# A change to a kernel

A Trainium2 kernel in Tile for eight cores. Each change is traced through the code before it is run; then its result is given, and at the end why.

## The reference

~~~python
import jax, jax.numpy as jnp
from jax import lax
import numpy as np
D_MODEL = 2048
BATCH = 1
SEQ = 256
DEPTH = 1
POOL_WIDTH = D_MODEL // 2
POOL_WINDOWS = (2, 4, 8, 16)
POOL_GROUP = POOL_WIDTH // len(POOL_WINDOWS)
LRU_WIDTH = D_MODEL // 2
LRU_HEADS = 8
LRU_HEAD_DIM = LRU_WIDTH // LRU_HEADS
CONV_WIDTH = 4
LRU_C = 8.0
MIX_WIDTH = POOL_WIDTH + LRU_WIDTH
IN_PROJ_WIDTH = POOL_WIDTH + 2 * LRU_WIDTH
PEER_HEADS = 8
PEER_N_KEYS = 128
PEER_N_EXPERTS = PEER_N_KEYS * PEER_N_KEYS
PEER_D_KEY = 256
PEER_HALF = PEER_D_KEY // 2
PEER_TOPK = 16
PEER_CHUNK = 128
EPS = 1e-6
kernel_name = "hybrid_pool_rglru_peer_block"
def rmsnorm(x, g):
    xf = x.astype(jnp.float32)
    y = xf * lax.rsqrt(jnp.mean(xf * xf, axis=-1, keepdims=True) + EPS)
    return (y * g.astype(jnp.float32)).astype(x.dtype)
def pool_mixer(u, pool_w, pool_b, pool_scale):
    B, S, _ = u.shape
    uf = u.astype(jnp.float32).reshape(B, S, len(POOL_WINDOWS), POOL_GROUP)
    csum = jnp.cumsum(uf, axis=1)
    pos = jnp.arange(1, S + 1, dtype=jnp.float32)[None, :, None]
    outs = []
    for g, w in enumerate(POOL_WINDOWS):
        c = csum[:, :, g]
        c_prev = jnp.pad(c, ((0, 0), (w, 0), (0, 0)))[:, :S]
        mean = (c - c_prev) / jnp.minimum(pos, float(w))
        outs.append(mean - uf[:, :, g])
    d = jnp.stack(outs, axis=2).astype(u.dtype)
    y = jnp.einsum('bsgi,gij->bsgj', d, pool_w) + pool_b
    return y.reshape(B, S, POOL_WIDTH) * pool_scale
def _lru_combine(left, right):
    a1, b1 = left
    a2, b2 = right
    return a1 * a2, a2 * b1 + b2
def rg_lru_mixer(xb, gate, conv_w, conv_b, gate_a_w, gate_a_b, gate_x_w, gate_x_b, lru_lambda):
    B, S, _ = xb.shape
    xp = jnp.pad(xb, ((0, 0), (CONV_WIDTH - 1, 0), (0, 0)))
    xc = conv_b + xp[:, 0:S] * conv_w[0]
    for k in range(1, CONV_WIDTH):
        xc = xc + xp[:, k:k + S] * conv_w[k]
    xh = xc.reshape(B, S, LRU_HEADS, LRU_HEAD_DIM)
    r = jax.nn.sigmoid(jnp.einsum('bshi,hij->bshj', xh, gate_a_w) + gate_a_b).reshape(B, S, LRU_WIDTH)
    i = jax.nn.sigmoid(jnp.einsum('bshi,hij->bshj', xh, gate_x_w) + gate_x_b).reshape(B, S, LRU_WIDTH)
    log_a = (LRU_C * r.astype(jnp.float32)) * jax.nn.log_sigmoid(lru_lambda.astype(jnp.float32))
    a = jnp.exp(log_a)
    mult = jnp.sqrt(-jnp.expm1(2.0 * log_a))
    b = mult * (i * xc).astype(jnp.float32)
    _, h = lax.associative_scan(_lru_combine, (a, b), axis=1)
    return h.astype(xb.dtype) * jax.nn.gelu(gate)
def peer_ffn(z, peer_wq, keys1, keys2, peer_u, peer_v):
    B, S, D = z.shape
    zt = z.reshape(-1, PEER_CHUNK, D)
    k1 = keys1.astype(jnp.float32)
    k2 = keys2.astype(jnp.float32)
    def chunk(zc):
        q = (zc @ peer_wq).astype(jnp.float32).reshape(PEER_CHUNK, PEER_HEADS, 2, PEER_HALF)
        s1 = jnp.einsum('chd,hkd->chk', q[:, :, 0], k1)
        s2 = jnp.einsum('chd,hkd->chk', q[:, :, 1], k2)
        v1, i1 = lax.top_k(s1, PEER_TOPK)
        v2, i2 = lax.top_k(s2, PEER_TOPK)
        cand = (v1[..., :, None] + v2[..., None, :]).reshape(PEER_CHUNK, PEER_HEADS, PEER_TOPK * PEER_TOPK)
        cand_idx = (i1[..., :, None] * PEER_N_KEYS + i2[..., None, :]).reshape(PEER_CHUNK, PEER_HEADS, PEER_TOPK * PEER_TOPK)
        top_s, top_pos = lax.top_k(cand, PEER_TOPK)
        expert = jnp.take_along_axis(cand_idx, top_pos, axis=-1)
        gate = jax.nn.softmax(top_s, axis=-1)
        u = jnp.take(peer_u, expert, axis=0)
        act = jax.nn.gelu(jnp.einsum('chkd,cd->chk', u, zc))
        v = jnp.take(peer_v, expert, axis=0)
        w = (gate * act.astype(jnp.float32)).astype(zc.dtype)
        return jnp.einsum('chk,chkd->cd', w, v).astype(zc.dtype)
    return lax.map(chunk, zt).reshape(B, S, D)
def setup_float32(seed: int = 0) -> dict:
    key = jax.random.key(0)
    ks = jax.random.split(key, 24)
    L = DEPTH
    f32 = jnp.float32
    def nrm(k, shape, scale):
        return jax.random.normal(k, shape, f32) * scale
    a0 = jax.random.uniform(ks[12], (L, LRU_WIDTH), f32, 0.9, 0.999) ** (1.0 / LRU_C)
    lru_lambda = jnp.log(a0) - jnp.log1p(-a0)
    return {
        "x": nrm(ks[0], (BATCH, SEQ, D_MODEL), 1.0),
        "norm1_g": 1.0 + nrm(ks[1], (L, D_MODEL), 0.02),
        "w_in": nrm(ks[2], (L, D_MODEL, IN_PROJ_WIDTH), D_MODEL ** -0.5),
        "pool_w": nrm(ks[3], (L, len(POOL_WINDOWS), POOL_GROUP, POOL_GROUP), POOL_GROUP ** -0.5),
        "pool_b": nrm(ks[4], (L, len(POOL_WINDOWS), POOL_GROUP), 0.01),
        "pool_scale": 1.0 + nrm(ks[5], (L, POOL_WIDTH), 0.02),
        "conv_w": nrm(ks[6], (L, CONV_WIDTH, LRU_WIDTH), CONV_WIDTH ** -0.5),
        "conv_b": nrm(ks[7], (L, LRU_WIDTH), 0.01),
        "gate_a_w": nrm(ks[8], (L, LRU_HEADS, LRU_HEAD_DIM, LRU_HEAD_DIM), LRU_HEAD_DIM ** -0.5),
        "gate_a_b": nrm(ks[9], (L, LRU_HEADS, LRU_HEAD_DIM), 0.01),
        "gate_x_w": nrm(ks[10], (L, LRU_HEADS, LRU_HEAD_DIM, LRU_HEAD_DIM), LRU_HEAD_DIM ** -0.5),
        "gate_x_b": nrm(ks[11], (L, LRU_HEADS, LRU_HEAD_DIM), 0.01),
        "lru_lambda": lru_lambda,
        "w_out": nrm(ks[13], (L, MIX_WIDTH, D_MODEL), MIX_WIDTH ** -0.5),
        "norm2_g": 1.0 + nrm(ks[14], (L, D_MODEL), 0.02),
        "peer_wq": nrm(ks[15], (L, D_MODEL, PEER_HEADS * PEER_D_KEY), D_MODEL ** -0.5),
        "peer_keys1": nrm(ks[16], (L, PEER_HEADS, PEER_N_KEYS, PEER_HALF), PEER_HALF ** -0.5),
        "peer_keys2": nrm(ks[17], (L, PEER_HEADS, PEER_N_KEYS, PEER_HALF), PEER_HALF ** -0.5),
        "peer_u": nrm(ks[18], (L, PEER_N_EXPERTS, D_MODEL), D_MODEL ** -0.5),
        "peer_v": nrm(ks[19], (L, PEER_N_EXPERTS, D_MODEL), PEER_HEADS ** -0.5),
        "norm_f_g": 1.0 + nrm(ks[20], (D_MODEL,), 0.02),
    }
def reference_float32(x, norm1_g, w_in, pool_w, pool_b, pool_scale, conv_w, conv_b, gate_a_w, gate_a_b,
              gate_x_w, gate_x_b, lru_lambda, w_out, norm2_g, peer_wq, peer_keys1, peer_keys2,
              peer_u, peer_v, norm_f_g):
    h = x
    for l in range(DEPTH):
        z = rmsnorm(h, norm1_g[l])
        proj = z @ w_in[l]
        u_pool = proj[..., :POOL_WIDTH]
        x_lru = proj[..., POOL_WIDTH:POOL_WIDTH + LRU_WIDTH]
        g_lru = proj[..., POOL_WIDTH + LRU_WIDTH:]
        y_pool = pool_mixer(u_pool, pool_w[l], pool_b[l], pool_scale[l])
        y_lru = rg_lru_mixer(x_lru, g_lru, conv_w[l], conv_b[l], gate_a_w[l], gate_a_b[l],
                             gate_x_w[l], gate_x_b[l], lru_lambda[l])
        y = jnp.concatenate([y_pool, y_lru], axis=-1)
        h = h + y @ w_out[l]
        h = h + peer_ffn(rmsnorm(h, norm2_g[l]), peer_wq[l], peer_keys1[l], peer_keys2[l],
                         peer_u[l], peer_v[l])
    return rmsnorm(h, norm_f_g)
_drawn_inputs = setup_float32
def setup_float32(seed=0):
    import zlib
    import numpy as np
    out = dict(_drawn_inputs(seed))
    spreads = {}
    factors = {'pool_b': 4.14,
     'pool_scale': 2.853,
     'gate_a_b': 64.0,
     'gate_x_b': 64.0,
     'norm_f_g': 8.265,
     'conv_b': 4.642,
     'norm2_g': 4.314}
    for name, (base, spread) in spreads.items():
        noise = np.random.default_rng([zlib.crc32(name.encode()), seed]).standard_normal(out[name].shape)
        drawn = base * np.exp(spread * noise) if base else spread * noise
        out[name] = __import__('jax').numpy.asarray(drawn.astype(out[name].dtype))
    for name, factor in factors.items():
        out[name] = (out[name] * factor).astype(out[name].dtype)
    return out
def setup_inputs():
    return {k: jnp.asarray(v).astype(jnp.bfloat16) for k, v in setup_float32(0).items()}
def reference(**inputs):
    out = reference_float32(**{k: v.astype(jnp.float32) for k, v in inputs.items()})
    return jax.tree.map(lambda v: v.astype(jnp.bfloat16), out)
~~~

## The kernel

This version passes the check below. Parts that the changes do not touch are left out, as marked.

~~~python
import concourse.bass as bass
from concourse import mybir
from concourse.kernels.custom_comms.operand import DstId, remote_transfer
from concourse.replica_groups import get_hbm_peer
BF = mybir.dt.bfloat16
F32 = mybir.dt.float32
U16 = mybir.dt.uint16
U32 = mybir.dt.uint32
ALU = mybir.AluOpType
ACTF = mybir.ActivationFunctionType
AX = mybir.AxisListType
RANK = ("core_a", "core_b", "hbm")
GROUPS = [list(range(8))]
EPS = 1e-6
NEG = -3.0e38
def input_shard_spec():
    return {
        "x": (None, None, "hbm"),
        "norm1_g": (None, "hbm"),
        "w_in": (None, "hbm", None),
        "pool_w": (None, ("core_a", "core_b"), None, "hbm"),
        "pool_b": (None, ("core_a", "core_b"), "hbm"),
# ... lines 23 to 31 left out
        "peer_wq": (None, None, RANK),
        "peer_keys1": (None, RANK, None, None),
        "peer_keys2": (None, RANK, None, None),
        "peer_u": (None, RANK, None),
    }
def allgather(cc, sem, out, in_, pattern, sizes=None):
    inc = cc.remote_dma_broadcast_einops(out, in_, remote_sem=sem, repeat=pattern, sizes=sizes)
    cc.wait_inc(sem, inc, acquire=[out])
def pair_send(tc, cc, sem, dst, src):
    for arm in tc.SwitchCoreId([mybir.EngineType.Pool], n=128):
        peer = get_hbm_peer(arm.pa)
        cc.remote_dma_fused([
            remote_transfer(dst_ids=[DstId(rid=peer.peer_routing_id, pnc=peer.peer_pid)],
                            dma_engine_mask=peer.peer_dma_mask, remote_sem=sem.sem, src=src, dst=dst)
        ])
    cc.wait_inc(sem, 16, acquire=[dst])
def alltoall(cc, sem, out, in_, pattern, sizes=None):
    inc = cc.remote_dma_broadcast_einops(out, in_, remote_sem=sem, rearrange=pattern, sizes=sizes)
    cc.wait_inc(sem, inc, acquire=[out])
def kernel(tc, ins, outs):
    nc = tc.nc
    ET = mybir.EngineType
    with (
        tc.tile_pool(name="sb", bufs=1) as sb,
        tc.tile_pool(name="ps", bufs=1, space=bass.MemoryType.PSUM) as ps,
    ):
        pid = nc.partition_id()
        with tc.manual_schedule(engines={ET.PE, ET.Activation, ET.DVE, ET.Pool, ET.SP}):
            body(tc, nc, sb, ps, pid, ins, outs)
def body(tc, nc, sb, ps, pid, ins, outs):
    V, S, T, G = nc.vector, nc.scalar, nc.tensor, nc.gpsimd
    def tile(shape, dt, name, tag=None, bufs=None):
        return sb.tile(shape, dt, name=name, tag=tag or name, bufs=bufs)
    def ps_t(shape, dt, name):
        return ps.tile(shape, dt, name=name, tag="T", bufs=2)
    def ps_m(shape, dt, name):
        return ps.tile(shape, dt, name=name, tag="M", bufs=2)
    def ps_a(shape, dt, name):
        return ps.tile(shape, dt, name=name, tag="A", bufs=4)
    def after(inst, mark):
        tc.add_manual_dep(inst, mark.name,
                          mybir.DependencyInfo(mybir.DependencyClass.Sync, mybir.DependencyReason.DATA),
                          reason="paced load")
    marks = tile([128, 4], F32, "marks")
    quad = pid // 2
    side = pid % 2
    other = 1 - side
    x_d = ins["x"][0]
    x = tile([128, 2, 1024], BF, "x", "slotT7")
    for a in range(2):
        nc.sync.dma_start(out=x[:, a], in_=x_d[a * 128 : (a + 1) * 128, :])
    pr1 = tile([8, 128], BF, "pr1")
    pr2 = tile([6, 128], BF, "pr2")
    pr4 = tile([4, 128], BF, "pr4")
    pr3 = tile([32, 128], BF, "pr3")
    S.dma_start(out=pr1[:], in_=ins["norm1_g"][0].rearrange("(k p) -> k p", p=128))
    S.dma_start(out=pr2[0:4], in_=ins["conv_w"][0])
    S.dma_start(out=pr2[4:5], in_=ins["conv_b"][:, :])
    S.dma_start(out=pr2[5:6], in_=ins["lru_lambda"][:, :])
# ... lines 91 to 93 left out
    G.affine_select(out=idf[:], in_=idf[:], compare_op=ALU.not_equal, fill=1.0, base=0,
                    pattern=[[-1, 128]], channel_multiplier=1)
    V.tensor_copy(out=idb[:], in_=idf[:])
    yall = tile([128, 2, 8, 256], BF, "yall", "slotX")
    rx_s = tile([128, 2], F32, "rx_s")
    rx_l = tile([128, 256], F32, "rx_l", "slotT4")
    rx_g = tile([128, 256], BF, "rx_g", "slotT5")
    rx_p = tile([128, 2, 256], BF, "rx_p", "slotT6")
    block_y = tc.collective(replica_groups=GROUPS, sems=6, stream="y",
                            shared_outs=[yall[:], rx_s[:], rx_l[:], rx_g[:], rx_p[:]])
    cc_y = block_y.__enter__()
    wtab = tile([128, 8], F32, "wtab")
    for g in range(4):
        G.memset(wtab[:, 2 * g : 2 * g + 2], float(2 << g))
    wcol = tile([128, 1], F32, "wcol")
    L = tile([128, 13, 256], F32, "L", "slotL")
    val, pm = L[:, 9:11], L[:, 11:13]
    tpos, P = tile([128, 17], F32, "tpos"), tile([128, 2, 256], BF, "P")
    G.iota(tpos[:], pattern=[[1, 17]], base=1, channel_multiplier=0, allow_small_or_imprecise_dtypes=True)
    G.tensor_copy(out=wcol[:], in_=wtab[:, bass.ds(pid, 1)])
    G.iota(val, pattern=[[-128, 2], [1, 256]], base=0, channel_multiplier=-1, allow_small_or_imprecise_dtypes=True)
    V.tensor_scalar(out=tpos[:], in0=tpos[:], scalar1=wcol[:], scalar2=None, op0=ALU.min)
    V.reciprocal(out=tpos[:], in_=tpos[:])
    rw = tpos[:, 16:17]
    V.tensor_scalar(out=tpos[:, 0:16], in0=tpos[:, 0:16], scalar1=wcol[:], scalar2=None, op0=ALU.mult)
    wis = [tile([128, 8, 512], BF, "wi0", "slotB0"), tile([128, 8, 256], BF, "wi1", "slotB1")]
    wi_d = ins["w_in"][0].rearrange("(k p) c -> p k c", p=128)
    gw = tile([128, 2, 128], BF, "gw")
    pw = tile([128, 2, 128], BF, "pw")
    for k in range(0, 8, 4):
        nc.sync.dma_start(out=wis[0][:, k : k + 4, 0:256], in_=wi_d[:, k : k + 4, bass.ds(quad * 256 + 1024, 256)])
    nc.sync.dma_start(out=wis[0][:, :, 256:512], in_=wi_d[:, :, bass.ds(quad * 256 + 2048, 256)])
    nc.sync.dma_start(out=pr4[0:1], in_=ins["gate_a_b"][0])
    nc.sync.dma_start(out=pr4[1:2], in_=ins["gate_x_b"][0])
    nc.sync.dma_start(out=pr4[2:3], in_=ins["pool_b"][0])
    nc.sync.dma_start(out=pr4[3:4], in_=ins["pool_scale"][:, :])
    nc.sync.dma_start(out=wis[1][:], in_=wi_d[:, :, bass.ds(quad * 256, 256)])
    nc.sync.dma_start(out=gw[:, 0], in_=ins["gate_a_w"][0, 0])
    nc.sync.dma_start(out=gw[:, 1], in_=ins["gate_x_w"][0, 0])
    nc.sync.dma_start(out=pw[:], in_=ins["pool_w"][0, 0].rearrange("(i p) j -> p i j", p=128))
    u_d = ins["peer_u"][0]
    u_st = {}
    def load_u(j, mark=None):
        jp, i = divmod(j, 2)
        if i == 0:
            tag = {3: "slotB0", 4: "slotB1", 7: "slotX"}.get(jp, "slotU")
            u_st[jp] = tile([128, 2, 2048], BF, f"u{jp}", tag, 3 if tag == "slotU" else None)
        d = nc.sync.dma_start(out=u_st[jp][:, i], in_=u_d[j * 128 : (j + 1) * 128, :])
        if mark is not None:
            after(d.ins, mark)
    wo = tile([128, 16, 256], BF, "wo", "slotO")
    wo_d = ins["w_out"][0].rearrange("(k p) c -> p k c", p=128)
    x_own = tile([128, 2, 256], BF, "x_own")
    nc.sync.dma_start(out=pr3[0:16], in_=ins["norm2_g"][0].rearrange("(k p) -> k p", p=128))
    nc.sync.dma_start(out=pr3[16:32], in_=ins["norm_f_g"][:].rearrange("(k p) -> k p", p=128))
    nhalf = tile([128, 2], F32, "nhalf")
    G.memset(nhalf[:], -0.5)
    onesf = tile([128, 128], F32, "onesf")
    G.memset(onesf[:], 1.0)
    onesb = tile([128, 128], BF, "onesb")
    G.memset(onesb[:], 1.0)
    epsc = tile([128, 1], F32, "epsc")
    G.memset(epsc[:], EPS)
    def rstd(out, ss_ap):
        S.activation(out=out, in_=ss_ap, func=ACTF.Sqrt, scale=1.0 / 2048, bias=epsc[:])
        V.reciprocal(out=out, in_=out)
    def warm(n, name):
        w = ps_m([128, 128], F32, name)
        for _ in range(n):
            T.matmul(w[:], lhsT=idb[:], rhs=idb[:], start=True, stop=True)
    pc = tile([128, 64], F32, "pc")
    g1c, g2c, gfc = pc[:, 0:16], pc[:, 32:48], pc[:, 48:64]
    cw = [pc[:, 16 + i : 17 + i] for i in range(4)]
    cb, lam, gab, gxb, pb, psc = (pc[:, 20 + i : 21 + i] for i in range(6))
    warm(18, "w0")
    p1 = ps_m([128, 8], BF, "p1")
    T.transpose(p1[:], pr1[:], idb[0:8, 0:8])
    V.tensor_copy(out=pc[:, 0:8], in_=p1[:])
    xg = tile([128, 8, 256], BF, "xg", "slotH", 1)
    ss = tile([128, 2], F32, "ss")
    r1 = tile([128, 2], F32, "r1")
    junk = tile([128, 2, 1024], BF, "junk", "slotO2")
    col = tile([128, 13], F32, "col")
    ab, ey, w1, lw, dd, ls = (col[:, i : i + 1] for i in range(6))
    ls4, nls4, hga, hgx = (col[:, 6 + i : 7 + i] for i in range(4))
    pbs = col[:, 12:13]
    pn = L[:, 7:9]
    G.tensor_scalar(out=pm, in0=val, scalar1=wcol[:], scalar2=rw, op0=ALU.is_lt, op1=ALU.mult)
    for a in range(2):
        S.activation(out=junk[:, a], in_=x[:, a], func=ACTF.Square, accum_out=ss[:, a : a + 1])
    pair_send(tc, cc_y, cc_y.sems[2], rx_s[:], ss[:])
    for a in range(2):
        tp = ps_t([128, 8, 128], BF, f"xT{a}")
        for k in range(8):
            T.transpose(tp[:, k], x[:, a, k * 128 : (k + 1) * 128], idb[:])
        kv = 8 if a == 0 else 5
        V.tensor_tensor(out=xg[:, 0:kv, a * 128 : (a + 1) * 128], in0=tp[:, 0:kv],
                        in1=pc[:, 0:kv].unsqueeze(2).to_broadcast([128, kv, 128]), op=ALU.mult)
        for k in range(kv, 8):
            S.activation(out=xg[:, k, a * 128 : (a + 1) * 128], in_=tp[:, k], func=ACTF.Copy, scale=pc[:, k : k + 1])
    p2 = ps_m([128, 6], BF, "p2")
    T.transpose(p2[:], pr2[:], idb[0:6, 0:6])
    warm(10, "w1")
    V.tensor_copy(out=pc[:, 16:22], in_=p2[:])
    V.tensor_scalar(out=ab, in0=lam, scalar1=-1.0, scalar2=None, op0=ALU.mult)
    V.tensor_tensor(out=ab, in0=ab, in1=lam, op=ALU.min)
    S.activation(out=ey, in_=ab, func=ACTF.Exp)
    V.tensor_scalar(out=w1, in0=ey, scalar1=1.0, scalar2=None, op0=ALU.add)
    S.activation(out=lw, in_=w1, func=ACTF.Ln)
    G.tensor_tensor(out=r1[:], in0=ss[:], in1=rx_s[:], op=ALU.add)
    G.tensor_scalar(out=r1[:], in0=r1[:], scalar1=1.0 / 2048, scalar2=EPS, op0=ALU.mult, op1=ALU.add)
    G.tensor_tensor(out=r1[:], in0=r1[:], in1=nhalf[:], op=ALU.pow)
    dgs = []
    for a in range(2):
        dg = tile([128, 128], F32, f"dg{a}")
        V.tensor_scalar(out=dg[:], in0=idf[:], scalar1=r1[:, a : a + 1], scalar2=None, op0=ALU.mult)
        dgs.append(dg)
    G.tensor_scalar(out=pn, in0=val, scalar1=0.0, scalar2=None, op0=ALU.is_ge)
    keys = tile([128, 2, 128], BF, "keys")
    lru_ps = ps_a([128, 2, 256], F32, "lru_ps")
    rb_ps = ps_m([128, 256], F32, "rb_ps")
    gat_ps = ps_a([128, 2, 256], F32, "gat_ps")
    wo_parts = [wo_d[:, 8:16], wo_d[:, 0:8]]
    def in_mm(dst, c0, i):
        for k in range(8):
            m = T.matmul(dst[:, i], lhsT=wis[0][:, k, bass.ds((other, side)[i] * 128 + c0, 128)], rhs=xg[:, k],
                         start=k == 0, stop=k == 7)
        return m
    m = in_mm(lru_ps, 0, 0)
    pay_l = tile([128, 256], F32, "pay_l", "slotT3")
    S.copy(out=pay_l[:], in_=lru_ps[:, 0])
    pair_send(tc, cc_y, cc_y.sems[3], rx_l[:], pay_l[:])
    d = nc.sync.dma_start(out=wo[:, 8:16], in_=wo_parts[0])
    after(d.ins, m.ins)
    p4 = ps_m([128, 4], BF, "p4")
    T.transpose(p4[:], pr4[:], idb[0:4, 0:4])
    in_mm(lru_ps, 0, 1)
    for a in range(2):
        T.matmul(rb_ps[:, a * 128 : (a + 1) * 128], lhsT=onesf[:], rhs=dgs[a][:], start=True, stop=True)
    rb1 = tile([128, 256], F32, "rb1")
    S.copy(out=rb1[:], in_=rb_ps[:])
    S.activation(out=col[:, 10:11], in_=w1, func=ACTF.Tanh)
    m = in_mm(gat_ps, 256, 0)
    pay_g = tile([128, 256], BF, "pay_g", "slotT2")
    S.copy(out=pay_g[:], in_=gat_ps[:, 0])
    in_mm(gat_ps, 256, 1)
    xpad = tile([128, 3 + 256], F32, "xpad")
    V.memset(xpad[:, 0:3], 0.0)
    xc, ta, tx, aa, tn, a2, hs, gg, gs = (L[:, i] for i in range(9))
    d = nc.sync.dma_start(out=wo[:, 0:8], in_=wo_parts[1])
    after(d.ins, m.ins)
    G.tensor_tensor(out=pm, in0=pm, in1=pn, op=ALU.mult)
    pair_send(tc, cc_y, cc_y.sems[4], rx_g[:], pay_g[:])
    G.tensor_tensor(out=pm[:, 0, 0:16], in0=pm[:, 0, 0:16], in1=tpos[:, 0:16], op=ALU.mult)
    G.tensor_scalar(out=pn, in0=val, scalar1=0.0, scalar2=-1.0, op0=ALU.is_equal, op1=ALU.mult)
    V.tensor_copy(out=pc[:, 22:26], in_=p4[:])
    V.tensor_scalar(out=dd, in0=w1, scalar1=-1.0, scalar2=1e-30, op0=ALU.add, op1=ALU.add)
    V.reciprocal(out=dd, in_=dd)
    V.scalar_tensor_tensor(out=lw, in0=lw, scalar=1e-30, in1=dd, op0=ALU.add, op1=ALU.mult)
    V.tensor_tensor(out=lw, in0=lw, in1=ey, op=ALU.mult)
    V.tensor_scalar(out=ls, in0=lam, scalar1=0.0, scalar2=None, op0=ALU.min)
    V.tensor_tensor(out=ls, in0=ls, in1=lw, op=ALU.subtract)
    V.tensor_scalar(out=hga, in0=gab, scalar1=0.5, scalar2=None, op0=ALU.mult)
    V.tensor_scalar(out=hgx, in0=gxb, scalar1=0.5, scalar2=None, op0=ALU.mult)
    V.tensor_scalar(out=ls4, in0=ls, scalar1=4.0, scalar2=None, op0=ALU.mult)
    V.tensor_scalar(out=nls4, in0=ls, scalar1=-4.0, scalar2=None, op0=ALU.mult)
    V.tensor_tensor(out=pbs, in0=pb, in1=psc, op=ALU.mult)
    G.tensor_tensor(out=P[:], in0=pm, in1=pn, op=ALU.add)
    V.tensor_tensor(out=xpad[:, 3:], in0=lru_ps[:, 1], in1=rx_l[:], op=ALU.add)
    V.tensor_tensor(out=xpad[:, 3:], in0=xpad[:, 3:], in1=rb1[:], op=ALU.mult)
    up_ps = [ps_a([128, 256], F32, f"up_ps{a}") for a in range(2)]
    pay_p = tile([128, 2, 256], BF, "pay_p", "slotT1")
    for a in range(2):
        for k in range(8):
            m = T.matmul(up_ps[a][:], lhsT=xg[:, k, a * 128 : (a + 1) * 128], rhs=wis[1][:, k], start=k == 0, stop=k == 7)
        if a == 0:
            load_u(0, m.ins)
        S.activation(out=pay_p[:, a], in_=up_ps[a][:], func=ACTF.Copy, scale=r1[:, a : a + 1])
    pair_send(tc, cc_y, cc_y.sems[5], rx_p[:], pay_p[:])
    load_u(1)
    nc.sync.dma_start(out=keys[:, 0], in_=ins["peer_keys1"][0, 0])
    nc.sync.dma_start(out=keys[:, 1], in_=ins["peer_keys2"][0, 0])
    for j in range(2, 3):
        load_u(j)
    G.tensor_copy(out=x_own[:], in_=x[:, :, bass.ds(quad * 256, 256)])
    V.tensor_scalar(out=xc, in0=xpad[:, 0:256], scalar1=cw[0], scalar2=cb, op0=ALU.mult, op1=ALU.add)
    for k in range(1, 4):
        V.scalar_tensor_tensor(out=xc, in0=xpad[:, k : k + 256], scalar=cw[k], in1=xc, op0=ALU.mult, op1=ALU.add)
    V.tensor_tensor(out=gg, in0=gat_ps[:, 1], in1=rx_g[:], op=ALU.add)
    V.tensor_tensor(out=gg, in0=gg, in1=rb1[:], op=ALU.mult)
    V.tensor_tensor(out=gs, in0=gg, in1=gg, op=ALU.mult)
    V.tensor_scalar(out=gs, in0=gs, scalar1=0.7978845608028654 * 0.044715, scalar2=0.7978845608028654,
                    op0=ALU.mult, op1=ALU.add)
    V.tensor_tensor(out=gs, in0=gs, in1=gg, op=ALU.mult)
    xcb = tile([128, 256], BF, "xcb")
    S.copy(out=xcb[:], in_=xc)
    ga_ps = ps_m([128, 256], F32, "ga_ps")
    T.matmul(ga_ps[:], lhsT=gw[:, 0], rhs=xcb[:], start=True, stop=True)
    gx_ps = ps_m([128, 256], F32, "gx_ps")
    T.matmul(gx_ps[:], lhsT=gw[:, 1], rhs=xcb[:], start=True, stop=True)
    S.activation(out=ta, in_=ga_ps[:], func=ACTF.Tanh, scale=0.5, bias=hga)
    S.activation(out=aa, in_=ta, func=ACTF.Exp, scale=ls4, bias=ls4)
    S.activation(out=tn, in_=ta, func=ACTF.Tanh, scale=nls4, bias=nls4)
    S.activation(out=tx, in_=gx_ps[:], func=ACTF.Tanh, scale=0.5, bias=hgx)
    S.activation(out=gs, in_=gs, func=ACTF.Tanh)
    V.tensor_tensor(out=a2, in0=aa, in1=aa, op=ALU.mult)
    V.scalar_tensor_tensor(out=tn, in0=a2, scalar=1.0, in1=tn, op0=ALU.add, op1=ALU.mult)
    S.activation(out=tn, in_=tn, func=ACTF.Sqrt)
    V.scalar_tensor_tensor(out=tx, in0=tx, scalar=1.0, in1=xc, op0=ALU.add, op1=ALU.mult)
    V.scalar_tensor_tensor(out=gg, in0=gs, scalar=1.0, in1=gg, op0=ALU.add, op1=ALU.mult)
    us = tile([128, 2, 256], BF, "us")
    for a in range(2):
        V.scalar_tensor_tensor(out=us[:, a], in0=up_ps[a][:], scalar=r1[:, a : a + 1], in1=rx_p[:, a],
                               op0=ALU.mult, op1=ALU.add)
    dps = ps_m([128, 2, 256], F32, "dps")
    for i in range(2):
        for a in range(2):
            T.matmul(dps[:, i], lhsT=us[:, a, i * 128 : (i + 1) * 128], rhs=P[:, a], start=a == 0, stop=a == 1)
    dT = tile([128, 2, 256], BF, "dT")
    S.copy(out=dT[:], in_=dps[:])
    V.scalar_tensor_tensor(out=tx, in0=tx, scalar=0.25, in1=tn, op0=ALU.mult, op1=ALU.mult)
    V.tensor_tensor_scan(out=hs, data0=aa, data1=tx, initial=0.0, op0=ALU.mult, op1=ALU.add)
    yl = tile([128, 256], BF, "yl")
    V.tensor_tensor(out=yl[:], in0=gg, in1=hs, op=ALU.mult)
    yp_ps = ps_m([128, 256], F32, "yp_ps")
    for i in range(2):
        T.matmul(yp_ps[:], lhsT=pw[:, i], rhs=dT[:, i], start=i == 0, stop=i == 1)
    yp = tile([128, 256], BF, "yp")
    S.activation(out=yp[:], in_=yp_ps[:], func=ACTF.Identity, scale=psc, bias=pbs)
    allgather(cc_y, cc_y.sems[0], yall[:, 1], yl[:], "R p f -> S p R f")
    allgather(cc_y, cc_y.sems[1], yall[:, 0], yp[:], "R p f -> S p R f")
    block_y.__exit__(None, None, None)
    m = G.memset(marks[:, 0:1], 0.0)
    wq = tile([128, 16, 256], BF, "wq", "slotQ")
    d = nc.sync.dma_start(out=wq[:], in_=ins["peer_wq"][0].rearrange("(k p) c -> p k c", p=128))
    after(d.ins, m.ins)
    hall = tile([128, 8, 2, 256], BF, "hall", "slotH", 1)
    hres = tile([128, 8, 2, 2, 16], BF, "hres")
    SR = tile([128, 8, 256], BF, "SR")
    SR1 = tile([128, 2, 8, 128], BF, "SR1")
    rts = [tile([128, 3, 16], F32, f"rt{a}") for a in range(2)]
    block_m = tc.collective(replica_groups=GROUPS, sems=8, stream="m",
                            shared_outs=[hall[:], hres[:], SR[:], SR1[:], rts[0][:], rts[1][:]])
    cc_m = block_m.__enter__()
    m = G.memset(marks[:, 0:1], 0.0)
    load_u(3, m.ins)
    iota128 = tile([128, 128], BF, "iota128")
    G.iota(iota128[:], pattern=[[1, 128]], base=0, channel_multiplier=0, allow_small_or_imprecise_dtypes=True)
    iotaE = tile([128, 128], BF, "iotaE")
    G.iota(iotaE[:], pattern=[[8, 2], [16, 8], [1, 8]], base=0, channel_multiplier=0,
           allow_small_or_imprecise_dtypes=True)
    iotap = tile([128, 1], F32, "iotap")
    G.iota(iotap[:], pattern=[[0, 1]], base=0, channel_multiplier=1, allow_small_or_imprecise_dtypes=True)
    blk = tile([128, 128], F32, "blk")
    G.memset(blk[:], 0.0)
    G.affine_select(out=blk[:], in_=blk[:], compare_op=ALU.is_gt, fill=1.0, base=1 - 16,
                    pattern=[[-16, 8], [0, 16]], channel_multiplier=1)
    G.affine_select(out=blk[:], in_=blk[:], compare_op=ALU.is_ge, fill=0.0, base=0,
                    pattern=[[-16, 8], [0, 16]], channel_multiplier=1)
    p3 = ps_m([128, 32], BF, "p3")
    T.transpose(p3[:], pr3[:], idb[0:32, 0:32])
    V.tensor_copy(out=pc[:, 32:64], in_=p3[:])
    g2own = tile([128, 2], F32, "g2own")
    V.tensor_copy(out=g2own[:], in_=g2c[:, bass.ds(side * 8 + quad * 2, 2)])
    uTs = {}
    def make_uT_half(j, h, eng):
# ... lines 360 to 363 left out
        for i in range(8):
            k = h * 8 + i
            T.transpose(tp[:, i], u_st[jp][:, i2, k * 128 : (k + 1) * 128], idb[:])
        dst = uTs[jp][:, i2, h * 8 : h * 8 + 8]
        if eng == "V":
            V.tensor_copy(out=dst, in_=tp[:])
        else:
            S.copy(out=dst, in_=tp[:])
    def make_uT(j, eng):
        for h in range(2):
            make_uT_half(j, h, eng[h])
    make_uT(0, "VS")
    make_uT_half(1, 0, "V")
    h_ps = [ps_a([128, 256], F32, f"h_ps{j}") for j in range(2)]
    for c in (1, 0):
        for j in range(2):
            for r in range(8):
                T.matmul(h_ps[j][:], lhsT=wo[:, c * 8 + r, j * 128 : (j + 1) * 128], rhs=yall[:, c, r],
                         start=c == 1 and r == 0, stop=c == 0 and r == 7)
            if c == 1:
                for a in range(2):
                    T.matmul(h_ps[j][:, a * 128 : (a + 1) * 128], lhsT=x_own[:, a, j * 128 : (j + 1) * 128],
                             rhs=idb[:], start=False, stop=False)
    hown = tile([128, 2, 256], BF, "hown")
    hpay = tile([128, 2, 256], BF, "hpay")
    for j in range(2):
        V.tensor_scalar(out=hpay[:, j], in0=h_ps[j][:], scalar1=g2own[:, j : j + 1], scalar2=None, op0=ALU.mult)
        S.copy(out=hown[:, j], in_=h_ps[j][:])
    for j in range(2):
        allgather(cc_m, cc_m.sems[7 * j], hall[:, :, j], hpay[:, j], "R p f -> S p R f")
    m = G.memset(marks[:, 1:2], 0.0)
    load_u(4, m.ins)
    for j in range(5, 14):
        load_u(j)
    def send_hres():
        alltoall(cc_m, cc_m.sems[1], hres[:], hown[:], "R p j (a S t) -> S p R j a t", sizes=dict(a=2, t=16))
    kT_ps = ps_m([128, 2, 128], BF, "kT_ps")
    for i in range(2):
        T.transpose(kT_ps[:, i], keys[:, i], idb[:])
    kT = tile([128, 2, 128], BF, "kT")
    V.tensor_copy(out=kT[:], in_=kT_ps[:])
    make_uT_half(1, 1, "S")
    make_uT(2, "SV")
    def block_of(r):
        return r % 2 * 4 + r // 2
    def owner_of(c):
        return c % 4 * 2 + c // 4
    qT = tile([128, 2, 256], BF, "qT")
    q_ps = [ps_a([128, 256], F32, f"q_ps{i}") for i in range(2)]
    for j in range(2):
        for i in range(2):
# ... lines 415 to 417 left out
    for i in range(2):
        S.copy(out=qT[:, i], in_=q_ps[i][:])
    scs = []
    for a in range(2):
        s_ps = ps_a([128, 2, 128], F32, f"s_ps{a}")
        for i in range(2):
            T.matmul(s_ps[:, i], lhsT=qT[:, i, a * 128 : (a + 1) * 128], rhs=kT[:, i], start=True, stop=True)
        sc = tile([128, 2, 128], F32, f"sc{a}")
        S.copy(out=sc[:], in_=s_ps[:])
        scs.append(sc)
    SSb = tile([128, 2, 2048], BF, "SSb", "slotL")
    SS = SSb[:, 0:1].rearrange("p x (s j a t) -> p x s j a t", s=8, j=8, a=2)
    SS1 = SSb[:, 1].rearrange("p (x s j t) -> p x s j t", x=2, s=8, j=8)
    sa_ps = {}
    def stage_a(j, part=None, kh=None):
        jp, i2 = divmod(j, 2)
        n0, n1 = (0, 256) if part is None else (part * 128, part * 128 + 128)
        if kh != 1:
            sa_ps[j] = ps_a([128, n1 - n0], F32, f"sa{j}_{part}")
        sa = sa_ps[j][:]
        for k in range(16) if kh is None else range(kh * 8, kh * 8 + 8):
            T.matmul(sa, lhsT=uTs[jp][:, i2, k], rhs=hall[:, owner_of(k // 2), k % 2, n0:n1], start=k == 0, stop=k == 15)
        if kh == 0:
            return
        if part is None:
            dst = SS[:, 0, :, j].rearrange("p s a t -> p a s t")
            src = sa.rearrange("p (a s t) -> p a s t", a=2, s=8)
        else:
            dst = SS1[:, part, :, j - 8]
            src = sa.rearrange("p (s t) -> p s t", s=8)
        S.copy(out=dst, in_=src)
    def exchange_s(part=None):
        if part is None:
            alltoall(cc_m, cc_m.sems[2], SR[:], SS[:, 0].rearrange("p s j a t -> p s (j a t)"), "R p S f -> S p R f")
        else:
            alltoall(cc_m, cc_m.sems[3 + part], SR1[:, part], SS1[:, part].rearrange("p s j t -> p s (j t)"),
                     "R p S f -> S p R f")
    iota16 = iota128[:, 0:16]
    I3s = []
    def topk(a):
# ... lines 458 to 468 left out
        V.tensor_copy(out=ixb[:], in_=ix[:])
        cand = tile([128, 16, 16], F32, f"cand{a}", "cand", 1)
        V.tensor_tensor(out=cand[:], in0=v16[:, 0].unsqueeze(2).to_broadcast([128, 16, 16]),
                        in1=v16[:, 1].unsqueeze(1).to_broadcast([128, 16, 16]), op=ALU.add)
        tv = tile([128, 16], F32, f"tv{a}", "tv", 2)
        pos = tile([128, 16], U16, f"pos{a}", "pos", 2)
        cf = cand[:].rearrange("p a b -> p (a b)")
        tmp2 = tile([128, 256], F32, f"mc{a}", "mc", 1)
        V.max(out=tv[:, 0:8], in_=cf)
        V.match_replace(out=tmp2[:], in_to_replace=tv[:, 0:8], in_values=cf, imm_value=NEG)
        V.max(out=tv[:, 8:16], in_=tmp2[:])
        V.max_index(out=pos[:, 0:8], in_max=tv[:, 0:8], in_values=cf)
        V.max_index(out=pos[:, 8:16], in_max=tv[:, 8:16], in_values=tmp2[:])
        pab = tile([128, 2, 16], U16, f"pab{a}", "pab", 2)
        V.tensor_scalar(out=pab[:, 0], in0=pos[:], scalar1=4, scalar2=None, op0=ALU.logical_shift_right)
        V.tensor_scalar(out=pab[:, 1], in0=pos[:], scalar1=15, scalar2=None, op0=ALU.bitwise_and)
        pabf = tile([128, 2, 16], BF, f"pabf{a}", "pabf", 2)
        V.tensor_copy(out=pabf[:], in_=pab[:])
        eq = tile([128, 2, 16, 16], BF, f"eq{a}", "eq", 1)
        V.tensor_tensor(out=eq[:], in0=pabf[:].unsqueeze(3).to_broadcast([128, 2, 16, 16]),
                        in1=iota16.unsqueeze(1).unsqueeze(1).to_broadcast([128, 2, 16, 16]), op=ALU.is_equal)
        V.tensor_tensor(out=eq[:], in0=eq[:], in1=ixb[:].unsqueeze(2).to_broadcast([128, 2, 16, 16]), op=ALU.mult)
        I3 = tile([128, 3, 16], F32, f"I3{a}", "I3", 2)
        V.tensor_reduce(out=I3[:, 0:2], in_=eq[:], axis=AX.X, op=ALU.add)
        V.tensor_scalar(out=I3[:, 2], in0=tv[:], scalar1=tv[:, 0:1], scalar2=None, op0=ALU.subtract)
        I3s.append(I3)
# ... lines 495 to 497 left out
    def send_routes(a):
        pt_ps = ps_m([16, 3, 128], F32, f"pt_ps{a}")
        for c in range(3):
            T.transpose(pt_ps[:, c], I3s[a][:, c], idf[:])
        pay = tile([16, 3, 128], F32, f"pay{a}", "pay", 2)
        S.copy(out=pay[:], in_=pt_ps[:])
        alltoall(cc_m, cc_m.sems[5 + a], rts[a][:], pay[:], "R k c (S t) -> S (R k) c t", sizes=dict(t=16))
    def decode_routes(a):
        rt = rts[a]
        ti = tile([128, 16], F32, f"ti{a}")
        G.tensor_scalar(out=ti[:], in0=rt[:, 0], scalar1=128.0, scalar2=None, op0=ALU.mult)
        G.tensor_tensor(out=ti[:], in0=ti[:], in1=rt[:, 1], op=ALU.add)
        G.tensor_copy(out=idxu[:, a], in_=ti[:])
        G.tensor_copy(out=i2b[:, a], in_=rt[:, 1])
        G.tensor_copy(out=i1b[:, a], in_=rt[:, 0])
    O2 = tile([128, 32, 128], BF, "O2", "slotO2")
    i2f = i2b[:].rearrange("p a t -> p (a t)")
    def one_hots(g):
        bp = ps_m([128, 4, 128], F32, f"bp{g}")
        for i in range(4):
            t = g * 4 + i
            T.matmul(bp[:, i], lhsT=i2f[:, t : t + 1].to_broadcast([128, 128]), rhs=idb[:], start=True, stop=True)
        V.tensor_scalar(out=O2[:, g * 4 : g * 4 + 4], in0=bp[:], scalar1=iotap[:], scalar2=None, op0=ALU.is_equal)
    O1 = tile([128, 2, 16, 128], BF, "O1", "slotB0")
    def one_hots1(a):
        V.tensor_tensor(out=O1[:, a], in0=i1b[:, a].unsqueeze(2).to_broadcast([128, 16, 128]),
                        in1=iotaE[:].unsqueeze(1).to_broadcast([128, 16, 128]), op=ALU.is_equal)
    selh = tile([128, 2, 4, 8], F32, "selh")
    def extract(half, g):
        e_ps = ps_a([128, 8, 64], F32, f"e_ps{half}{g}")
        for i in range(8):
            if half == 0:
                sv = SR[:].rearrange("p c (j t) -> p (c j) t", j=8)[:, :, g * 8 + i]
            else:
                sv = SR1[:, g // 2].rearrange("p c (j t) -> p (c j) t", j=8)[:, :, (g % 2) * 8 + i]
            T.matmul(e_ps[:, i], lhsT=O2[:, g * 8 + i], rhs=sv, start=True, stop=True)
        pr = tile([128, 8, 64], F32, f"pr{half}{g}", "pr", 1)
        V.tensor_tensor(out=pr[:], in0=e_ps[:],
                        in1=O1[:, g // 2, (g % 2) * 8 : (g % 2) * 8 + 8, half * 64 : half * 64 + 64], op=ALU.mult)
        V.tensor_reduce(out=selh[:, half, g], in_=pr[:], axis=AX.X, op=ALU.add)
    v_d = ins["peer_v"][0]
    vslots = ["slotO", "slotQ", "slotT0", "slotU", "slotT1", "slotT2", "slotB1", "slotT3", "slotU", "slotU", "slotX"]
    vslots += ["slotT4", "slotT5", "slotT6", "slotT7", "slotO"]
    vts = []
    def gather(n):
        tag = vslots[n]
        vt = tile([128, 2, 2048], BF, f"v{n}", tag, 3 if tag == "slotU" else None)
        for i in range(2):
            a, t = divmod(n * 2 + i, 16)
            G.indirect_dma_start(out=vt[:, i], out_offset=None, in_=v_d,
                                 in_offset=bass.IndirectOffsetOnAxis(ap=idxu[:, a, t : t + 1], axis=0))
        vts.append(vt)
    rb2 = tile([128, 2, 16], F32, "rb2")
    sqh = tile([128, 16, 32], BF, "sqh", "sqf")
    hresn = tile([128, 2, 4, 2, 32], BF, "hresn")
    def norm2_squares():
        for b in range(2):
            S.copy(out=hresn[:, b], in_=hres[:].rearrange("p (q b) j a t -> p b q j (a t)", b=2)[:, b])
        S.activation(out=sqh[:], in_=hres[:].rearrange("p r j a t -> p (r j) (a t)"), func=ACTF.Square)
    def norm2():
        n_ps = ps_m([128, 32], F32, "n_ps")
        for c in range(16):
            T.matmul(n_ps[:], lhsT=onesb[:], rhs=sqh[:, c], start=c == 0, stop=c == 15)
        rstd(rb2[:].rearrange("p a t -> p (a t)"), n_ps[:])
    gate = tile([128, 2, 16], F32, "gate")
    def softmax_exp():
        for a in range(2):
            V.tensor_tensor(out=gate[:, a], in0=rts[a][:, 2], in1=rb2[:, a], op=ALU.mult)
        S.activation(out=gate[:], in_=gate[:], func=ACTF.Exp)
    def softmax():
        z_ps = ps_m([128, 2, 16], F32, "z_ps")
        T.matmul(z_ps[:], lhsT=blk[:], rhs=gate[:], start=True, stop=True)
        rz = tile([128, 2, 16], F32, "rz")
        V.reciprocal(out=rz[:], in_=z_ps[:])
        V.tensor_tensor(out=gate[:], in0=gate[:], in1=rz[:], op=ALU.mult)
# ... lines 573 to 577 left out
    def weights(g):
        V.tensor_tensor(out=sel[:, g], in0=selh[:, 0, g], in1=selh[:, 1, g], op=ALU.add)
        V.tensor_tensor(out=sel[:, g], in0=sel[:, g], in1=rb2g[:, g], op=ALU.mult)
        S.activation(out=sel[:, g], in_=sel[:, g], func=ACTF.Gelu_apprx_tanh)
        V.tensor_tensor(out=wb[:, g], in0=sel[:, g], in1=gateg[:, g], op=ALU.mult)
    od = outs[0][0].rearrange("(a r t) (c f) -> a t c r f", a=2, r=8, f=256)
    o_pss = {}
    hresf = hresn[:].rearrange("p b q j t -> p (b q j) t")
    def mix(g0, n, t0, t1):
        if g0 not in o_pss:
            o_pss[g0] = ps_a([128, 16, n], F32, f"o_ps{g0}")
        o_ps = o_pss[g0]
        for t in range(t0, t1):
            m, i = divmod(t, 2)
            for c in range(16):
                T.matmul(o_ps[:, c, t - g0 : t - g0 + 1], lhsT=vts[m][:, i, c * 128 : (c + 1) * 128],
                         rhs=wbt[:, t : t + 1], start=True, stop=True)
# ... lines 595 to 597 left out
        V.tensor_tensor(out=y[:], in0=o_pss[g0][:], in1=hresf[:, :, g0 : g0 + n], op=ALU.add)
# ... lines 599 to 605 left out
        V.tensor_reduce(out=sr[:], in_=sqf[:].rearrange("p c t -> p t c"), axis=AX.X, op=ALU.add)
        s8 = tile([128, n, 8], F32, f"s8{g0}")
        V.tensor_copy(out=s8[:], in_=sr[:].unsqueeze(2).to_broadcast([128, n, 8]))
        V.tensor_tensor(out=yo[:].rearrange("p i t c -> p c i t"), in0=y[:].rearrange("p (c i) t -> p c i t", i=2),
                        in1=gfc.rearrange("p (c i) -> p c i", i=2).unsqueeze(3).to_broadcast([128, 8, 2, n]),
                        op=ALU.mult)
# ... lines 612 to 620 left out
        S.activation(out=rf[0 : n * 8], in_=f_ps[:], func=ACTF.Sqrt, scale=1.0 / 2048, bias=epsc[0 : n * 8])
        fst["last"] = V.reciprocal(out=rf[0 : n * 8], in_=rf[0 : n * 8])
        yt = tile([n * 8, 256], BF, f"yt{g0}")
        V.tensor_scalar(out=yt[:], in0=yt_ps[:].rearrange("p i d -> p (i d)"), scalar1=rf[0 : n * 8], scalar2=None,
                        op0=ALU.mult)
        fst[g0] = yt
    def fin_of(g0, n):
        p0 = g0 % 16 * 8
        return fins[p0 : p0 + n * 8, g0 // 16]
    def finish_c(g0, n, slot):
        allgather(cc_f, cc_f.sems[slot], fin_of(g0, n), fst[g0][:], "R p f -> S p R f")
    def store(g0, n, mark=None):
        a, t0 = divmod(g0, 16)
        d = nc.sync.dma_start(out=od[a, t0 : t0 + n].rearrange("t c r f -> (t c) r f"), in_=fin_of(g0, n))
        if mark is not None:
            after(d.ins, mark)
    def step(j, lead, eng="SS", part=None, halves=(0, 1)):
        for kh in halves:
            if lead is not None:
                make_uT_half(lead, kh, eng[kh])
            stage_a(j, part, kh)
# ... lines 642 to 699 left out
    S.activation(out=col[:, 10:11], in_=col[:, 10:11], func=ACTF.Gelu_apprx_tanh)
# ... lines 701 to 721 left out
    S.activation(out=col[:, 11:12], in_=epsc[:], func=ACTF.Sqrt)
# ... lines 723 to 753 left out
~~~

## The check

Each version is built for the chip and then run in the instruction-level simulator with its race detector on. The run must end, and the outputs must be finite and agree with the reference within bounds. A version can fail by a data race, a semaphore race, a deadlock, NaN or inf, wrong values, a read of memory that it has not written, or a refusal by the build. The simulator fills memory that was never written with NaN and refuses most reads of bytes that still belong to an earlier tile. Tile gives a tile its slot at its first write; tiles of one tag take their slots in the order in which the code first writes them, while other ready work may be reordered; a deadlock over slots is found when the kernel is built.

## Change 1, to the kernel above

~~~diff
--- before.py
+++ after.py
@@ -186,7 +186,7 @@
         tp = ps_t([128, 8, 128], BF, f"xT{a}")
         for k in range(8):
             T.transpose(tp[:, k], x[:, a, k * 128 : (k + 1) * 128], idb[:])
-        kv = 8 if a == 0 else 5
+        kv = 8
         V.tensor_tensor(out=xg[:, 0:kv, a * 128 : (a + 1) * 128], in0=tp[:, 0:kv],
                         in1=pc[:, 0:kv].unsqueeze(2).to_broadcast([128, kv, 128]), op=ALU.mult)
         for k in range(kv, 8):
@@ -203,47 +203,47 @@
     G.tensor_tensor(out=r1[:], in0=ss[:], in1=rx_s[:], op=ALU.add)
     G.tensor_scalar(out=r1[:], in0=r1[:], scalar1=1.0 / 2048, scalar2=EPS, op0=ALU.mult, op1=ALU.add)
     G.tensor_tensor(out=r1[:], in0=r1[:], in1=nhalf[:], op=ALU.pow)
+    keys = tile([128, 2, 128], BF, "keys")
+    rb_ps = ps_m([128, 256], F32, "rb_ps")
+    wo_parts = [wo_d[:, 8:16], wo_d[:, 0:8]]
+    def in_mm(name, c0, head):
+        acc = ps_a([128, 256], F32, name)
+        for k in range(8):
+            m = T.matmul(acc[:], lhsT=wis[0][:, k, bass.ds(head * 128 + c0, 128)], rhs=xg[:, k],
+                         start=k == 0, stop=k == 7)
+        return acc, m
+    lru_tx, m = in_mm("lru_tx", 0, other)
+    pay_l = tile([128, 256], F32, "pay_l", "slotT3")
+    V.tensor_copy(out=pay_l[:], in_=lru_tx[:])
+    pair_send(tc, cc_y, cc_y.sems[3], rx_l[:], pay_l[:])
+    d = nc.sync.dma_start(out=wo[:, 8:16], in_=wo_parts[0])
+    after(d.ins, m.ins)
     dgs = []
     for a in range(2):
         dg = tile([128, 128], F32, f"dg{a}")
         V.tensor_scalar(out=dg[:], in0=idf[:], scalar1=r1[:, a : a + 1], scalar2=None, op0=ALU.mult)
         dgs.append(dg)
     G.tensor_scalar(out=pn, in0=val, scalar1=0.0, scalar2=None, op0=ALU.is_ge)
-    keys = tile([128, 2, 128], BF, "keys")
-    lru_ps = ps_a([128, 2, 256], F32, "lru_ps")
-    rb_ps = ps_m([128, 256], F32, "rb_ps")
-    gat_ps = ps_a([128, 2, 256], F32, "gat_ps")
-    wo_parts = [wo_d[:, 8:16], wo_d[:, 0:8]]
-    def in_mm(dst, c0, i):
-        for k in range(8):
-            m = T.matmul(dst[:, i], lhsT=wis[0][:, k, bass.ds((other, side)[i] * 128 + c0, 128)], rhs=xg[:, k],
-                         start=k == 0, stop=k == 7)
-        return m
-    m = in_mm(lru_ps, 0, 0)
-    pay_l = tile([128, 256], F32, "pay_l", "slotT3")
-    S.copy(out=pay_l[:], in_=lru_ps[:, 0])
-    pair_send(tc, cc_y, cc_y.sems[3], rx_l[:], pay_l[:])
-    d = nc.sync.dma_start(out=wo[:, 8:16], in_=wo_parts[0])
-    after(d.ins, m.ins)
+    lru_ps, m = in_mm("lru_ps", 0, side)
     p4 = ps_m([128, 4], BF, "p4")
     T.transpose(p4[:], pr4[:], idb[0:4, 0:4])
-    in_mm(lru_ps, 0, 1)
     for a in range(2):
         T.matmul(rb_ps[:, a * 128 : (a + 1) * 128], lhsT=onesf[:], rhs=dgs[a][:], start=True, stop=True)
     rb1 = tile([128, 256], F32, "rb1")
     S.copy(out=rb1[:], in_=rb_ps[:])
     S.activation(out=col[:, 10:11], in_=w1, func=ACTF.Tanh)
-    m = in_mm(gat_ps, 256, 0)
+    gat_tx, m = in_mm("gat_tx", 256, other)
     pay_g = tile([128, 256], BF, "pay_g", "slotT2")
-    S.copy(out=pay_g[:], in_=gat_ps[:, 0])
-    in_mm(gat_ps, 256, 1)
+    V.tensor_copy(out=pay_g[:], in_=gat_tx[:])
+    gat_ps, m2 = in_mm("gat_ps", 256, side)
     xpad = tile([128, 3 + 256], F32, "xpad")
     V.memset(xpad[:, 0:3], 0.0)
     xc, ta, tx, aa, tn, a2, hs, gg, gs = (L[:, i] for i in range(9))
     d = nc.sync.dma_start(out=wo[:, 0:8], in_=wo_parts[1])
     after(d.ins, m.ins)
+    load_u(0, m2.ins)
+    pair_send(tc, cc_y, cc_y.sems[4], rx_g[:], pay_g[:])
     G.tensor_tensor(out=pm, in0=pm, in1=pn, op=ALU.mult)
-    pair_send(tc, cc_y, cc_y.sems[4], rx_g[:], pay_g[:])
     G.tensor_tensor(out=pm[:, 0, 0:16], in0=pm[:, 0, 0:16], in1=tpos[:, 0:16], op=ALU.mult)
     G.tensor_scalar(out=pn, in0=val, scalar1=0.0, scalar2=-1.0, op0=ALU.is_equal, op1=ALU.mult)
     V.tensor_copy(out=pc[:, 22:26], in_=p4[:])
@@ -258,28 +258,20 @@
     V.tensor_scalar(out=ls4, in0=ls, scalar1=4.0, scalar2=None, op0=ALU.mult)
     V.tensor_scalar(out=nls4, in0=ls, scalar1=-4.0, scalar2=None, op0=ALU.mult)
     V.tensor_tensor(out=pbs, in0=pb, in1=psc, op=ALU.mult)
-    G.tensor_tensor(out=P[:], in0=pm, in1=pn, op=ALU.add)
-    V.tensor_tensor(out=xpad[:, 3:], in0=lru_ps[:, 1], in1=rx_l[:], op=ALU.add)
+    V.tensor_tensor(out=xpad[:, 3:], in0=lru_ps[:], in1=rx_l[:], op=ALU.add)
     V.tensor_tensor(out=xpad[:, 3:], in0=xpad[:, 3:], in1=rb1[:], op=ALU.mult)
     up_ps = [ps_a([128, 256], F32, f"up_ps{a}") for a in range(2)]
     pay_p = tile([128, 2, 256], BF, "pay_p", "slotT1")
-    for a in range(2):
+    def pool_mm(a):
         for k in range(8):
-            m = T.matmul(up_ps[a][:], lhsT=xg[:, k, a * 128 : (a + 1) * 128], rhs=wis[1][:, k], start=k == 0, stop=k == 7)
-        if a == 0:
-            load_u(0, m.ins)
+            T.matmul(up_ps[a][:], lhsT=xg[:, k, a * 128 : (a + 1) * 128], rhs=wis[1][:, k], start=k == 0, stop=k == 7)
+    def pool_pay(a):
         S.activation(out=pay_p[:, a], in_=up_ps[a][:], func=ACTF.Copy, scale=r1[:, a : a + 1])
-    pair_send(tc, cc_y, cc_y.sems[5], rx_p[:], pay_p[:])
-    load_u(1)
-    nc.sync.dma_start(out=keys[:, 0], in_=ins["peer_keys1"][0, 0])
-    nc.sync.dma_start(out=keys[:, 1], in_=ins["peer_keys2"][0, 0])
-    for j in range(2, 3):
-        load_u(j)
-    G.tensor_copy(out=x_own[:], in_=x[:, :, bass.ds(quad * 256, 256)])
+    pool_mm(0)
     V.tensor_scalar(out=xc, in0=xpad[:, 0:256], scalar1=cw[0], scalar2=cb, op0=ALU.mult, op1=ALU.add)
     for k in range(1, 4):
         V.scalar_tensor_tensor(out=xc, in0=xpad[:, k : k + 256], scalar=cw[k], in1=xc, op0=ALU.mult, op1=ALU.add)
-    V.tensor_tensor(out=gg, in0=gat_ps[:, 1], in1=rx_g[:], op=ALU.add)
+    V.tensor_tensor(out=gg, in0=gat_ps[:], in1=rx_g[:], op=ALU.add)
     V.tensor_tensor(out=gg, in0=gg, in1=rb1[:], op=ALU.mult)
     V.tensor_tensor(out=gs, in0=gg, in1=gg, op=ALU.mult)
     V.tensor_scalar(out=gs, in0=gs, scalar1=0.7978845608028654 * 0.044715, scalar2=0.7978845608028654,
@@ -291,7 +283,17 @@
     T.matmul(ga_ps[:], lhsT=gw[:, 0], rhs=xcb[:], start=True, stop=True)
     gx_ps = ps_m([128, 256], F32, "gx_ps")
     T.matmul(gx_ps[:], lhsT=gw[:, 1], rhs=xcb[:], start=True, stop=True)
+    pool_mm(1)
+    pool_pay(0)
     S.activation(out=ta, in_=ga_ps[:], func=ACTF.Tanh, scale=0.5, bias=hga)
+    pool_pay(1)
+    pair_send(tc, cc_y, cc_y.sems[5], rx_p[:], pay_p[:])
+    load_u(1)
+    nc.sync.dma_start(out=keys[:, 0], in_=ins["peer_keys1"][0, 0])
+    nc.sync.dma_start(out=keys[:, 1], in_=ins["peer_keys2"][0, 0])
+    load_u(2)
+    G.tensor_tensor(out=P[:], in0=pm, in1=pn, op=ALU.add)
+    G.tensor_copy(out=x_own[:], in_=x[:, :, bass.ds(quad * 256, 256)])
     S.activation(out=aa, in_=ta, func=ACTF.Exp, scale=ls4, bias=ls4)
     S.activation(out=tn, in_=ta, func=ACTF.Tanh, scale=nls4, bias=nls4)
     S.activation(out=tx, in_=gx_ps[:], func=ACTF.Tanh, scale=0.5, bias=hgx)
@@ -299,12 +301,12 @@
     V.tensor_tensor(out=a2, in0=aa, in1=aa, op=ALU.mult)
     V.scalar_tensor_tensor(out=tn, in0=a2, scalar=1.0, in1=tn, op0=ALU.add, op1=ALU.mult)
     S.activation(out=tn, in_=tn, func=ACTF.Sqrt)
-    V.scalar_tensor_tensor(out=tx, in0=tx, scalar=1.0, in1=xc, op0=ALU.add, op1=ALU.mult)
-    V.scalar_tensor_tensor(out=gg, in0=gs, scalar=1.0, in1=gg, op0=ALU.add, op1=ALU.mult)
     us = tile([128, 2, 256], BF, "us")
     for a in range(2):
         V.scalar_tensor_tensor(out=us[:, a], in0=up_ps[a][:], scalar=r1[:, a : a + 1], in1=rx_p[:, a],
                                op0=ALU.mult, op1=ALU.add)
+    V.scalar_tensor_tensor(out=tx, in0=tx, scalar=1.0, in1=xc, op0=ALU.add, op1=ALU.mult)
+    V.scalar_tensor_tensor(out=gg, in0=gs, scalar=1.0, in1=gg, op0=ALU.add, op1=ALU.mult)
     dps = ps_m([128, 2, 256], F32, "dps")
     for i in range(2):
         for a in range(2):
~~~

### Trace

1. The diff, hunk by hunk.
   - `kv = 8`: VectorE writes all eight k-blocks of `xg` for a = 1; the ScalarE loop becomes `range(8, 8)`.
   - `in_mm` now makes its own PSUM tile per call, tag "A" (bufs=4): `lru_tx`, `lru_ps`, `gat_tx`, `gat_ps`, each [128, 256] F32. `keys` and `rb_ps` move up.
   - The copies into `pay_l` and `pay_g` move from ScalarE to VectorE. The sends on `sems[3]` and `sems[4]`, the `wo[:, 8:16]` load and `load_u(0, m2.ins)` move.
   - `pool_mm` and `pool_pay` replace the loop over `up_ps`; `pool_mm(1)` comes after `gx_ps`.
   - The send on `sems[5]`, `load_u(1)`, the key loads, `load_u(2)`, the `P` add and the `x_own` copy move to after the gate arithmetic.
   - The `us` loop moves ahead of two VectorE lines on `tx` and `gg`.

2. `kv = 8`: `V.tensor_tensor(out=xg[:, 0:kv, ...], in0=tp[:, 0:kv], in1=pc[:, 0:kv]...)`. The a = 0 trip already had this shape. `pc[:, 0:8]` is written by `V.tensor_copy(out=pc[:, 0:8], in_=p1[:])` earlier. Only one tensor input is in PSUM, which satisfies the limit the Trainium skill gives on its PSUM page. For a = 1, blocks 5 to 7 now come from VectorE with the same product. Every byte of `xg` is still written.

3. Slots of tag "A". Can six tiles in four slots block? The first writes run `lru_tx` (0), `lru_ps` (1), `gat_tx` (2), `gat_ps` (3), `up_ps0` (0), `up_ps1` (2), then `h_ps0` (1) and `h_ps1` (3).
   - `up_ps0` waits for `V.tensor_copy(out=pay_l[:], in_=lru_tx[:])`, which needs only the `lru_tx` matmuls.
   - `up_ps1` waits for `V.tensor_copy(out=pay_g[:], in_=gat_tx[:])`, which stands ahead of the `xpad` add on VectorE. `pool_mm(1)` stands after the `ga_ps` matmul, which needs `xcb`, made from `xpad`. That read has therefore already happened.
   - `h_ps0` and `h_ps1` wait for the reads of `lru_ps` and `gat_ps` into `xpad` and `gg`, both before `block_y` closes.
   No cycle appears.

4. Slots of tag "M". `rb_ps` is called earlier, but the first writes remain `p1`, `p2`, `w1`, `p4`, `rb_ps`, `ga_ps`, `gx_ps`, `dps`, `yp_ps`. `ga_ps` and `gx_ps` take the slots of `p4` and `rb_ps`; that of `p4` is released by `V.tensor_copy(out=pc[:, 22:26], in_=p4[:])`, which precedes `xc` on VectorE. The sequence of this tag is unchanged.

5. Queue orders around the sends.
   - Pool: the `r1` operations, send `rx_l`, `pn` is_ge, send `rx_g`, the `pm` products, `pn` is_equal, send `rx_p`, `P`, `x_own`.
   - VectorE: copy `pay_l`, `dg0` and `dg1`, copy `pay_g`, and so on.
   Does `pay_l` depend on anything that Pool does later? Its source needs `wis[0]` and `xg`, neither from Pool after `r1`. `dg` needs `r1`, which Pool issues before the `rx_l` send. `pay_g` needs `gat_tx`, whose matmuls follow the `rb_ps` matmuls that need `dg`; nothing there waits on Pool beyond `r1`. Each core sends before it waits, so two peers cannot hold each other.

6. The `rx_p` send: `pay_p` comes from `pool_pay(0)` and `pool_pay(1)`. ScalarE runs `xcb`, `pool_pay(0)`, `ta`, `pool_pay(1)`. TensorE runs `ga_ps`, `gx_ps`, `pool_mm(1)`. `pool_pay(1)` needs `up_ps1`, which does not need ScalarE beyond `xcb`. The send completes. `sems[2]` to `sems[5]` each still carry one pair_send, so the counts are unchanged.

7. The names. `m` for the `wo[:, 0:8]` load is now the `gat_tx` matmul, and `m2` is the `gat_ps` one; both exist before use. `u0` is first written before `u1`, so the order of `slotU` holds. The printed lines contain no remaining use of `lru_ps[:, 1]` or `gat_ps[:, 1]`. The dtype and memory of the VectorE copies are legal: PSUM reads, SBUF writes.

8. The moved line `G.tensor_tensor(out=P[:], in0=pm, in1=pn, op=ALU.add)`. Which bytes are `pm` and `pn`? `val, pm = L[:, 9:11], L[:, 11:13]` and `pn = L[:, 7:9]`. Another set of names covers the same tile: `xc, ta, tx, aa, tn, a2, hs, gg, gs = (L[:, i] for i in range(9))`. By index, `xc` = 0, `ta` = 1, `tx` = 2, `aa` = 3, `tn` = 4, `a2` = 5, `hs` = 6, `gg` = 7, `gs` = 8. So `pn[:, 0]` is `gg` and `pn[:, 1]` is `gs`.

9. The writers of L[:, 7:9] in code order after the change, up to the Tanh, with the `P` add among them:
   - `G.tensor_scalar(out=pn, in0=val, ... op0=ALU.is_ge)`, used by `pm = pm * pn`;
   - `G.tensor_scalar(out=pn, in0=val, scalar1=0.0, scalar2=-1.0, op0=ALU.is_equal, op1=ALU.mult)`, the minus-one diagonal;
   - `V.tensor_tensor(out=gg, in0=gat_ps[:], in1=rx_g[:], op=ALU.add)`, then `gg * rb1`;
   - `V.tensor_tensor(out=gs, in0=gg, in1=gg, ...)`, the polynomial, then `gs * gg`;
   - only now `G.tensor_tensor(out=P[:], in0=pm, in1=pn, op=ALU.add)`;
   - later `S.activation(out=gs, in_=gs, func=ACTF.Tanh)`.
   In the code before the change, the `P` add stood ahead of the `xpad` add and therefore ahead of the first write of `gg`.

10. Could the schedule still let the add see the diagonal? Tile derives dependencies from the accesses in the order of the code, so the add is a read after VectorE's writes of `gg` and `gs`, and waits for them. These are views of one tile `L`, so no stale-tile refusal applies, and the bytes are written. The ordering is therefore definite and not a race: `gg` waits for the is_equal write, `P` waits for the last `gs` product, and the Tanh waits for `P`. No cycle results, since none of the `gg` and `gs` lines waits on `P` or on the `rx_p` send.

11. The values. For a = 0, `P[:, 0]` becomes the pooling band plus the normalised gate projection of this head, [128 channels, 256 tokens], dense and of order 1. For a = 1, `P[:, 1]` gets the band plus the argument of the gate's tanh. The intended term is -1 on one diagonal and 0 elsewhere. `dps` then sums `us` against `P` over 256 rows, so each element gains a sum of 256 products of order-1 numbers, about 16 in size, and loses the `- uf` term. It continues through `dT`, `yp_ps`, `yp` and the allgather into `yall[:, 0]`, which is half of the input of the output projection on every core.

12. Can this turn into NaN instead? The corrupted terms are finite and moderate. The norm divides by a positive root. `I3[:, 2]` is the score minus the maximum, so the softmax exponent stays at or below zero. `topk` is partly left out; its printed lines show nothing that makes inf of finite scores.

13. The remaining moves. `x_own` still reads `x` ("slotT7") before the gathers take that slot. The `us` loop reads `up_ps` and `rx_p` after the send's acquire. `tx` and `gg` after it keep their operands, with `gs` past Tanh. These are clean.

14. Weighing: the slot tags, sends and engine changes close. One fault stands, and it is certain on every schedule: `P` is built from the gate data that overwrote `pn` in L[:, 7:9]. Every access is ordered and every byte is written, so the run should end with finite outputs that disagree with the reference.

Verdict before the run: it gives wrong values (chance of passing: 3 in 100).

### Result

The version gave wrong values.

~~~text
AssertionError: relative error 1.404121e+00 > 2e-2
assert 1.4041206918865103 < 0.02
~~~

## Trying a fix

Steps 8 to 11 already found this fault. The 1.404121e+00 against the bound 2e-2 is the output error from `P`, built after `gg` and `gs` overwrote `pn` in `L[:, 7:9]`. The add has to precede the first write of `gg`, as Pool's next instruction after the is_equal line.

~~~diff
--- before.py
+++ after.py
@@ -247,4 +247,5 @@
     G.tensor_tensor(out=pm[:, 0, 0:16], in0=pm[:, 0, 0:16], in1=tpos[:, 0:16], op=ALU.mult)
     G.tensor_scalar(out=pn, in0=val, scalar1=0.0, scalar2=-1.0, op0=ALU.is_equal, op1=ALU.mult)
+    G.tensor_tensor(out=P[:], in0=pm, in1=pn, op=ALU.add)
     V.tensor_copy(out=pc[:, 22:26], in_=p4[:])
     V.tensor_scalar(out=dd, in0=w1, scalar1=-1.0, scalar2=1e-30, op0=ALU.add, op1=ALU.add)
@@ -293,5 +294,4 @@
     nc.sync.dma_start(out=keys[:, 1], in_=ins["peer_keys2"][0, 0])
     load_u(2)
-    G.tensor_tensor(out=P[:], in0=pm, in1=pn, op=ALU.add)
     G.tensor_copy(out=x_own[:], in_=x[:, :, bass.ds(quad * 256, 256)])
     S.activation(out=aa, in_=ta, func=ACTF.Exp, scale=ls4, bias=ls4)
~~~

The add now reads `pm` and the diagonal before VectorE's first write of `gg`, which has to wait for that read. `P` is a tile of its own, so its early write overlaps nothing, and the add waits on no transfer that a peer withholds. The sends, the PSUM slots and the `x_own` copy stay as changed. The risk left is a second fault that the wrong values hid, in the moved sends or left-out lines; it seems small. Chance of passing: 93 in 100.

The patched version passed the check.

The run confirms the cure: the add again reads the diagonal before `gg` is written. The patched version was not run on a chip. "The add has to precede the first write of `gg`" is too strong: bytes of its own for `pn` would also do. The patch gives up the late place of the add, which again precedes the `rx_p` send on Pool, and keeps the other moves. No printed line shows another place to mend.

## Why change 1 failed

The rule comes from the code: `pn` and the pair `gg`, `gs` are two sets of names for the same bytes, so the last read of the diagonal through `pn` has to come before the first write through the other names, unless the diagonal has bytes of its own.

In the passing kernel only the place of the `P` add ahead of the gate lines protected it. A chip would compute the same wrong matrix (not run); the code settles that.

The trace in hindsight. Steps 8 and 9 decided it: the two sets of names over `L`, then the writers of slices 7 and 8 in code order. Step 10's view that the overwrite is ordered, not a race, holds.

Step 4 is false in "the first writes remain `p1`, `p2`": `warm(18, "w0")` writes `w0` first. With two slots `ga_ps` and `gx_ps` still follow `p4` and `rb_ps`.

Step 10 is false in "none of the `gg` and `gs` lines waits on `P`": the Tanh into `gs`, as the same step says, and the later `V.scalar_tensor_tensor(out=gg, ...)` both wait for that read. The same sentence's "or on the `rx_p` send" is false too: Pool issues the send before the add that the Tanh waits for, and that later `gg` line follows the `us` loop, which needs `rx_p`. There is still no cycle: the add waits for the `gg` and `gs` lines ahead of it, and the send needs `pay_p`; neither needs the Tanh or that later `gg` line. In the patched version the add comes earlier, and the first writes of `gg` and `gs` wait for it; it needs nothing from them.

Step 11's "about 16" is an estimate. Step 12 leaned on the partly left-out `topk`.

To carry over. When a change moves a read past other instructions, resolve every name to its tile and index range, and check whether a line now ahead of the read writes those bytes under another name. Ordering by the scheduler then guarantees the wrong data and does not save it.
